# A change to a kernel

A Trainium2 kernel in raw Bass. Each change is traced through the code before it is run; then its result is given, and at the end why.

## The inputs

From the reference program:

~~~python
D_MODEL = 1024
BATCH = 1
SEQ = 2048
DEPTH = 1
HEAD_DIM = 64
N_HEADS_A = 8
N_HEADS_B = 8
WIDTH_A = N_HEADS_A * HEAD_DIM
WIDTH_B = N_HEADS_B * HEAD_DIM
MIX_WIDTH = WIDTH_A + WIDTH_B
IN_SIZES = (WIDTH_A, WIDTH_A, WIDTH_A, WIDTH_B, WIDTH_B, WIDTH_B, MIX_WIDTH)
IN_COLS = sum(IN_SIZES)
DILATED_CONFIGS = ((128, 1), (512, 4), (2048, 16))
BLK = 128
N_BUCKETS = 32
MAX_DISTANCE = 2048
LN_EPS = 1e-5
DEEPNORM_ALPHA = (2.0 * DEPTH) ** 0.25
DEEPNORM_BETA = (8.0 * DEPTH) ** -0.25
kernel_name = "hybrid_dilated_stickbreaking_deepnorm"
_drawn_inputs = setup_inputs
def setup_inputs(seed: int = 0) -> dict:
    key = jax.random.key(seed)
    ks = jax.random.split(key, 10)
    x = jax.random.normal(ks[0], (BATCH, SEQ, D_MODEL), jnp.float32)
    ln0_g = 1.0 + 0.02 * jax.random.normal(ks[1], (D_MODEL,), jnp.float32)
    ln0_b = 0.02 * jax.random.normal(ks[2], (D_MODEL,), jnp.float32)
    col_scale = np.ones((IN_COLS,), np.float32)
    offs = np.concatenate([[0], np.cumsum(IN_SIZES)])
    col_scale[offs[2]:offs[3]] = DEEPNORM_BETA
    col_scale[offs[5]:offs[6]] = DEEPNORM_BETA
    w_in = (jax.random.normal(ks[3], (DEPTH, D_MODEL, IN_COLS), jnp.float32)
            * (D_MODEL ** -0.5) * jnp.asarray(col_scale))
    w_out = (jax.random.normal(ks[4], (DEPTH, MIX_WIDTH, D_MODEL), jnp.float32)
             * (MIX_WIDTH ** -0.5) * DEEPNORM_BETA)
    b_out = 0.02 * jax.random.normal(ks[5], (DEPTH, D_MODEL), jnp.float32)
    ln_g = 1.0 + 0.02 * jax.random.normal(ks[6], (DEPTH, D_MODEL), jnp.float32)
    ln_b = 0.02 * jax.random.normal(ks[7], (DEPTH, D_MODEL), jnp.float32)
    rel_bias = 0.5 * jax.random.normal(ks[8], (N_BUCKETS, N_HEADS_A), jnp.float32)
    return {"x": x, "ln0_g": ln0_g, "ln0_b": ln0_b, "w_in": w_in, "w_out": w_out,
            "b_out": b_out, "ln_g": ln_g, "ln_b": ln_b, "rel_bias": rel_bias}
def setup_inputs(seed=0):
    import zlib
    import numpy as np
    out = dict(_drawn_inputs(seed))
    spreads = {}
    factors = {'ln0_b': 2.73, 'b_out': 3.228, 'ln_g': 2.74, 'ln_b': 2.868, 'rel_bias': 8.0}
    for name, (base, spread) in spreads.items():
        noise = np.random.default_rng([zlib.crc32(name.encode()), seed]).standard_normal(out[name].shape)
        drawn = base * np.exp(spread * noise) if base else spread * noise
        out[name] = __import__('jax').numpy.asarray(drawn.astype(out[name].dtype))
    for name, factor in factors.items():
        out[name] = (out[name] * factor).astype(out[name].dtype)
    return out
~~~

## The kernel

This version passes the check below. Parts that the changes do not touch are left out, as marked.

~~~python
from contextlib import ExitStack
import numpy as np
import concourse.bass as bass
from concourse import mybir
F32 = mybir.dt.float32
F32R = mybir.dt.float32r
ALU = mybir.AluOpType
ACT = mybir.ActivationFunctionType
T = 2048
D = 1024
DH = 64
HEADS = 8
# ... lines 13 to 15 left out
P = 128
KD = D // P
TB = T // P
CH = 512
NCH = T // CH
QB = CH // P
# ... lines 22 to 62 left out
class Memory:
# ... lines 64 to 66 left out
    def sb(self, name, shape, dtype=F32):
        return self.stack.enter_context(self.nc.sbuf_tensor(name, shape, dtype))
    def ps(self, name, shape=(P, CH)):
        return self.stack.enter_context(self.nc.psum_tensor(name, list(shape), F32))
    def ring(self, name, n, shape, dtype=F32):
        return [self.sb(f"{name}{i}", shape, dtype) for i in range(n)]
    def banks(self, name, n):
        return [self.ps(f"{name}{i}") for i in range(n)]
    def sems(self, name, n):
        return [self.sem(f"{name}{i}") for i in range(n)]
    def sem(self, name):
        self.semaphores.append(self.stack.enter_context(self.nc.semaphore(name)))
        return self.semaphores[-1]
SEGMENTS = (("qk", 3 * WIDTH, 2 * WIDTH, 8), ("vb", 5 * WIDTH, 0, 4), ("va", 2 * WIDTH, 0, 4),
            ("gate", GATE_COL + WIDTH, WIDTH, 4), ("qk", 0, 0, 8), ("gate", GATE_COL, 0, 4))
TILES = [(kind, row + P * j, j) for kind, _, row, tiles in SEGMENTS for j in range(tiles)]
W_TILES = 20
A_TILES = len(TILES) - W_TILES
HALF = KD // 2
PASSES = 2
LEAD = 4
PAIRS = (W_TILES - LEAD) // 2
PRODUCTS = 7
RING = 9
SUMS = 7
# ... lines 92 to 98 stand in the diff
    BANK = (0, 1, 2, 3, 0, 1, 3)
    T2_, T1_, T3_, T4_ = range(4)
# ... lines 101 to 117 stand in the diff
        if kind in ("vb", "va"):
            V_INDEX[n] = len(V_INDEX)
    V_RESULTS = list(V_INDEX)
# ... lines 121 to 126 stand in the diff
        return PER_PASS * p + LEAD * chunk + t
    def led(p, s, t):
        return p * (STEPS * LEAD + PRODUCTS * PAIRS) + s * LEAD + t + 1
    def made(p, i, r):
        return p * (STEPS * LEAD + PRODUCTS * PAIRS) + STEPS * LEAD + PRODUCTS * i + r + 1
# ... lines 132 to 139 left out
        elif i in VALUE_PAIRS:
# ... lines 141 to 147 left out
    def block_split(p, i, r):
        return p * (LEAD + PRODUCTS * PAIRS) + LEAD + PRODUCTS * i + SPLIT_ORDER.index(r) + 1
    def slot_of(p, e):
        return (p * (2 * LEAD + PRODUCTS * PAIRS) + e) % RING
    def emptied(p, e):
        e -= RING
        if e < 0:
            if p == 0:
                return 0
            p, e = p - 1, e + 2 * LEAD + PRODUCTS * PAIRS
        if e < 2 * LEAD:
# ... lines 159 to 173 stand in the diff
        g_col = m.sb("g_col", [P, KD])
# ... lines 175 to 185 stand in the diff
        F, p1, tin = spare[:5], spare[5], spare[6:]
        x_loaded = m.sems("x_loaded", 2 * QB)
# ... lines 188 to 191 left out
        xh_done, tp_done = m.sem("xh_done"), m.sem("tp_done")
        shift_step, shift_done, x_first_done = m.sem("shift_step"), m.sem("shift_done"), m.sem("x_first_done")
# ... lines 194 to 200 stand in the diff
        first_done, second_done = m.sem("first_done"), m.sem("second_done")
# ... lines 202 to 208 stand in the diff
            s = slot_of(p, e) * HALF
            return slice(s, s + HALF)
        def f_tile(p, i, c):
            return F[{C11: 0, C21: 1 + i % 2, C12: 3, C22: 4}[c]]
        def source(n):
            p, rest = divmod(n, PER_PASS)
            if rest < 2 * LEAD:
                chunk, t = divmod(rest, LEAD)
# ... lines 217 to 219 left out
        def values_ready(n):
            p, rest = divmod(n, PER_PASS)
            i, c = divmod(rest - 2 * LEAD, 4)
            return sum_done, summed(p, i, WHOLE[c])
        def toe_row(c):
# ... lines 225 to 237 stand in the diff
            elif kind == "gate":
# ... lines 239 to 245 stand in the diff
                            va_d[1][j, :, ch, :].rearrange("(b p) x -> p b x", p=P),
                            va_d[2][j, cols, :].rearrange("(b p) x -> p b x", p=P)):
                    sp.dma_start(dst, src).then_inc(done, 16)
        def close(sp, c):
# ... lines 250 to 265 stand in the diff
        def _(sp):
            def load_x(n):
# ... lines 268 to 279 stand in the diff
            for t in range(LEAD):
                load_lead(t)
            for n in range(QB):
                load_x(QB + n)
            sp.wait_ge(rb_set, 2)
            sp.dma_start(rb[0:N_BUCKETS, :], rel_bias).then_inc(rb_loaded, 16)
            for p in range(PASSES):
                if p > 0:
                    sp.wait_ge(second_done, result(p - 1, PAIRS - 1, C22) + 1)
# ... lines 289 to 325 stand in the diff
                            return
                if p + 1 < PASSES:
                    for c in (C12, C21, C22):
                        store(sp, result(p, PAIRS - 1, c))
        @block.gpsimd
        def _(pool):
            def root(n):
                chunk, m = divmod(n, QB)
# ... lines 334 to 336 left out
                if chunk % 2 == 0:
                    if chunk > 0 and m == 0:
                        pool.wait_ge(x_first_done, QB * (chunk // 2))
                    pool.tensor_scalar(shift[:, m:m + 1], mv[:, n, 0:1], -1.0, None, ALU.mult).then_inc(shift_step, 1)
# ... lines 341 to 369 left out
        def _(pe):
            def transposes(p, s):
                chunk, k = 2 * p + s // KD, K_OF[s]
# ... lines 373 to 395 left out
            def lead(p, s):
                chunk, k = s // KD, K_OF[s]
# ... lines 398 to 418 left out
            def product(p, i, r):
# ... lines 420 to 432 left out
                last.then_inc(used, 1)
            def transpose_values(n):
                v = V_INDEX[n]
                if KIND[n] == "vb":
                    pe.wait_ge(tin_done, V_VB.index(n) + 1)
                    src = tin[V_VB.index(n) % 2]
                else:
# ... lines 440 to 447 stand in the diff
                    pe.wait_ge(second_done, early(n // PER_PASS, 1, LEAD - 1) + 1)
                for b in range(QB):
                    last = pe.transpose(vtp[v % V_SLOTS][:, b * P:(b + 1) * P], src[:, b * P:(b + 1) * P], ident[:])
                last.then_inc(vtp_done, 1)
            V_VB = [n for n in V_RESULTS if KIND[n] == "vb"]
            pe.wait_ge(ident_step, 2)
            for p in range(PASSES):
# ... lines 455 to 457 left out
                for s in range(STEPS):
                    lead(p, s)
                    if s + T_SLOTS < STEPS:
                        transposes(p, s + T_SLOTS)
                for i in range(PAIRS):
                    for r in range(PRODUCTS):
                        product(p, i, r)
                        if r == 4 and i in VALUE_PAIRS:
# ... lines 466 to 476 stand in the diff
        def _(act):
# ... lines 478 to 480 left out
            def high_lead(p, t):
                act.wait_ge(lead_loaded[t], 16 * (p + 1))
                if p > 0:
                    act.wait_ge(used, emptied(p, 2 * t + 1))
                s = slot_of(p, 2 * t) * HALF
# ... lines 486 to 492 stand in the diff
                    src = sums[r].rearrange("p (k c) -> p k c", k=HALF)
                if p > 0 or i > 0 or r != A11:
                    act.wait_ge(used, emptied(p, 2 * LEAD + PRODUCTS * i + r))
                act.activation(w_hi[:, w_block(p, 2 * LEAD + PRODUCTS * i + r), :], src, ACT.Copy).then_inc(w_hi_done, 1)
            def produce(p, s):
                chunk, k = s // KD, K_OF[s]
                act.wait_ge(tp_done, STEPS * p + s + 1)
                if p > 0 and s == 0:
                    act.wait_ge(h_stored, 16 * H_PIECES)
                    act.wait_ge(used, made(p - 1, PAIRS - 1, S1))
                if p > 0 and s == HALF:
                    act.wait_ge(used, made(p - 1, PAIRS - 1, PRODUCTS - 1))
                whole = full[(k < HALF) == (chunk == 1)][:, k, :]
                act.activation(whole, tp[s % T_SLOTS][:], ACT.Identity,
                               scale=g_col[:, k:k + 1], bias=b_col[:, k:k + 1]).then_inc(full_done, 1)
                act.wait_ge(full_done, STEPS * p + s + 1)
                act.activation(h_hi[chunk][:, k, :], whole, ACT.Copy).then_inc(hi_done, 1)
            def high_t(p, j, which):
# ... lines 511 to 515 left out
                act.activation(h_hi[tile][:, k + j, :], full[tile - 2][:, k + j, :], ACT.Copy).then_inc(t_hi_done, 1)
            def copy_p1(p, i):
                act.wait_ge(used, made(p, i, 0))
                if i > 0:
                    act.wait_ge(sum_done, summed(p, i - 1, U2))
# ... lines 521 to 542 stand in the diff
                    act.activation(hi, src, ACT.Sigmoid).then_inc(first_done, 1)
            def norm_first(n):
                m = n % QB
                act.wait_ge(shift_done, QB * (n // (2 * QB)) + m + 1)
                act.activation(x_even[m][:], x_even[m][:], ACT.Identity, scale=rstd[:, n:n + 1], bias=shift[:, m:m + 1]) \
                    .then_inc(x_first_done, 1)
# ... lines 549 to 552 left out
            for p in range(PASSES):
# ... lines 554 to 575 left out
                for i in range(PAIRS):
                    for r in range(PRODUCTS):
# ... lines 578 to 600 left out
                        else:
                            if r == 0:
                                high_block(p, i, S4)
                                high_block(p, i, S2)
                            if r == 1:
                                high_block(p, i, S1)
# ... lines 607 to 626 stand in the diff
                            produce(p + 1, 0)
                            produce(p + 1, 1)
            first(result(PASSES - 1, PAIRS - 1, C21))
        @block.vector
        def _(dve):
            V_VB = [n for n in V_RESULTS if KIND[n] == "vb"]
            def moments(n):
                dve.wait_ge(x_loaded[n % (2 * QB)], 16 * (n // (2 * QB) + 1))
                for half in range(2):
                    last = dve.bn_stats(stats[n % 2][:, 6 * half:6 * half + 6],
                                        x_tile(n)[:, half * CH:(half + 1) * CH])
                last.then_inc(stats_done, 1)
                dve.wait_ge(stats_done, n + 1)
                dve.bn_aggr(mv[:, n, :], stats[n % 2][:]).then_inc(mv_done, 1)
# ... lines 641 to 649 left out
            def low_block(p, i, r):
                dve.wait_ge(w_hi_done, block_split(p, i, r))
                if r in (A11, A12, A22):
                    src = raw[r == A22][:, 0:HALF, :] if r == A11 else raw[r == A22][:, HALF:KD, :]
                else:
                    src = sums[r].rearrange("p (k c) -> p k c", k=HALF)
                s = w_block(p, 2 * LEAD + PRODUCTS * i + r)
                dve.tensor_tensor(w_lo[:, s, :], src, w_hi[:, s, :].bitcast(F32), ALU.subtract).then_inc(w_split, 1)
            def low_h(p, s):
                chunk, k = s // KD, K_OF[s]
# ... lines 660 to 680 left out
            def weigh(p, i, which):
                n = 4 * (PAIRS * p + i)
# ... lines 683 to 689 stand in the diff
                elif which == S1:
                    dve.wait_ge(s_done, n + 1)
                    dve.tensor_tensor(sums[S1], a21, a22, ALU.add).then_inc(s_done, 1)
                elif which == S2:
                    dve.wait_ge(s_done, n + 2)
                    dve.tensor_tensor(sums[S2], sums[S1], a11, ALU.subtract).then_inc(s_done, 1)
                else:
                    dve.wait_ge(s_done, n + 3)
                    dve.tensor_tensor(sums[S4], a12, sums[S2], ALU.subtract).then_inc(s_done, 1)
# ... lines 699 to 735 left out
            def second(n):
                kind = KIND[n]
                dve.wait_ge(first_done, n + 1)
# ... lines 739 to 753 stand in the diff
                else:
                    last = dve.tensor_tensor(lo, src, hi, ALU.mult)
                last.then_inc(second_done, 1)
# ... lines 757 to 759 left out
            for p in range(PASSES):
# ... lines 761 to 800 left out
                for i in range(PAIRS):
                    last_of_pass = p + 1 < PASSES and i == PAIRS - 1
                    for r in range(PRODUCTS):
# ... lines 804 to 807 left out
                        if r == 4:
# ... lines 809 to 816 stand in the diff
                            combine(p, i, SUM12)
                        if i == 0:
                            if r == 0:
                                low_block(p, 0, A12)
# ... lines 821 to 838 left out
                            if r == 4:
                                low_t(p, 2, T3_)
                                low_t(p, 3, T3_)
                                low_block(p, 0, S3)
# ... lines 843 to 848 stand in the diff
                        else:
                            if r == 0:
# ... lines 851 to 853 left out
                                low_block(p, i, S4)
                                low_block(p, i, S2)
                            if r == 1:
                                low_block(p, i, S1)
# ... lines 858 to 876 stand in the diff
                            differences(result(p, i - 1, (C12, C21, C22)[r]))
                        if PAIR_KIND[i] == "vb" and r == 3:
# ... lines 879 to 884 stand in the diff
            combine(PASSES - 1, PAIRS - 1, SUM21)
# ... lines 886 to 892 stand in the diff
        self.last_first, self.last_second = last_first, last_second
        self.weights_split = weights_split
        self.used, self.made = used, made
        self.sums, self.vend_stored, self.stores = sums, vend_stored, stores
# ... lines 897 to 901 left out
class HeadTiles:
    QK_LOADS = 5
    FIRST_LOADS = NCH * QK_LOADS
    def __init__(self, nc, stack, h_hi, h_lo, h_last):
        m = Memory(nc, stack)
        hi, lo = h_hi[:].rearrange("p k c -> p (k c)"), h_lo[:].rearrange("p k c -> p (k c)")
        last = h_last[:].rearrange("p k c -> p (k c)")
# ... lines 909 to 917 left out
        for tiles, name in ((self.k_both, "k_both"), (self.q_hi2, "q_hi2"), (self.q_lo0, "q_lo0")):
# ... lines 919 to 930 left out
        for dst, src in pairs:
# ... lines 932 to 934 left out
    def load_qk(self, sp, qk_hi_d, qk_lo_d, head, par, loaded, cols=slice(0, T)):
# ... lines 936 to 946 left out
def stick_phase(nc, block, front, heads, a_stored, y_stored, h_hi, h_lo, w_tiles, h_d, qk_hi_d, qk_lo_d, gate_d, dv_d, vend_d,
# ... lines 948 to 950 left out
    STEPS = len(UNITS) * QB
# ... lines 952 to 954 left out
    W_SLOTS, Z_SLOTS, T_SLOTS, PART_SLOTS, Q_SLOTS = 12, 2, 2, 4, 3
# ... lines 956 to 959 left out
    FIRST = KD * 3
    H_PIECES = 4
# ... lines 962 to 967 left out
    def deal():
# ... lines 969 to 977 left out
        done, out = 0.227 * FIRST, []
# ... lines 979 to 986 left out
    def a_group(a):
        kind, row, _ = TILES[W_TILES + a % A_TILES]
# ... lines 989 to 992 left out
    with ExitStack() as stack:
# ... lines 994 to 1011 left out
        for slot in range(Q_SLOTS):
# ... lines 1013 to 1015 left out
        st = m.ring("st_a", 2, [P, 2 * CH])
# ... lines 1017 to 1039 left out
        def store_a(sp, a):
            kind, row, ch = a_group(a)
            cols = slice(ch * CH, (ch + 1) * CH)
            sp.wait_ge(a_second, a + 1)
            hi, lo = st[a % 2][:, 0:CH], st[a % 2][:, CH:2 * CH]
# ... lines 1045 to 1053 left out
        def _(sp):
# ... lines 1055 to 1063 left out
            def load_q(n):
                if n >= Q_SLOTS:
                    sp.wait_ge(z_done, LAST[n - Q_SLOTS] + 1)
                h, g = divmod(n, NCH)
                row, cols = Q_ROW + h * DH, slice(g * CH, (g + 1) * CH)
                for dst, src in ((q_hi2[n % Q_SLOTS][0:DH, :], qk_hi_d), (q_hi2[n % Q_SLOTS][DH:P, :], qk_hi_d),
                                 (q_lo0[n % Q_SLOTS][0:DH, :], qk_lo_d)):
                    sp.dma_start(dst.bitcast(F32), src[row:row + DH, cols]).then_inc(q_loaded[n % Q_SLOTS], 16)
# ... lines 1072 to 1087 left out
            def load_h(ch, piece):
                sp.wait_ge(a_done, A_TILES * (ch - 1))
                part, piece = divmod(piece, H_PIECES)
                ks = slice(piece * KD // H_PIECES, (piece + 1) * KD // H_PIECES)
                tile = (h_hi, h_lo)[part][ch % 2]
                sp.dma_start(tile[:, ks, :].bitcast(F32), h_d[ch - 2, part, :, ks, :]).then_inc(h_loaded[ch % 2], 16)
# ... lines 1094 to 1101 left out
                heads.load_bias(sp, toe_d, 0, 0)
            later = {}
# ... lines 1104 to 1110 stand in the diff
            for c in range(NCH):
                plan(10 + 6 * c, load_k, 1, c)
                plan(13 + 6 * c, load_dv, 1, c)
# ... lines 1114 to 1136 left out
            sp.wait_ge(front.used, front.made(PASSES - 1, last - 1, PRODUCTS - 1))
            load_k(0, 0)
            load_k(0, 1)
            sp.wait_ge(*front.weights_split)
            load_wa(0)
            load_wa(1)
            sp.wait_ge(front.used, front.made(PASSES - 1, last, 3))
# ... lines 1144 to 1154 stand in the diff
            front.settle(sp)
            sp.dma_start(ends[:], vend_d.rearrange("(h d) b -> d h b", d=DH)).then_inc(ends_loaded, 16)
# ... lines 1157 to 1163 left out
        def _(pool):
            def split_wa(a):
                pool.wait_ge(wa_loaded[a % 2], 16 * (a // 2 + 1))
                if a >= 2:
                    pool.wait_ge(a_done, a - 1)
                pool.tensor_copy(wa_hi[a % 2][:], wa_raw[a % 2][:]).then_inc(wa_hi_done, 1)
# ... lines 1170 to 1175 stand in the diff
            split_wa(1)
            pool.wait_ge(wa_split, 2)
            pool.wait_ge(front.used, front.made(PASSES - 1, PAIRS - 1, 5))
            for slot in range(Q_SLOTS):
                pool.memset(q_lo0[slot][DH:P, :].bitcast(F32), 0.0).then_inc(q_zeros_set, 1)
# ... lines 1181 to 1211 left out
        def _(pe):
# ... lines 1213 to 1250 left out
            def project(steps):
                for step in steps:
                    a, rest = divmod(step, KD * 3)
                    k, part = divmod(rest, 3)
# ... lines 1255 to 1279 left out
        def _(act):
# ... lines 1281 to 1297 left out
            def first(a):
# ... lines 1299 to 1301 left out
                hi = st[a % 2][:, 0:CH]
# ... lines 1303 to 1320 left out
        def _(dve):
# ... lines 1322 to 1349 left out
            def second(a):
                dve.wait_ge(a_first, a + 1)
                hi, lo = st[a % 2][:, 0:CH], st[a % 2][:, CH:2 * CH]
# ... lines 1353 to 1378 left out
def dilated_phase(nc, block, stick, heads, tail, w_out, qk_hi_d, qk_lo_d, gate_d, va_d, toe_d, ident, y_d):
    TURN_HEADS = 2
    PAIRS = HEADS // TURN_HEADS
    NTILE = TB
    ORDER = (2, 1, 0)
# ... lines 1384 to 1386 left out
    def make_bunches():
        out = []
        for c in ORDER:
            tiles, size = tiles_of(c), (4 if c == 2 else 2)
# ... lines 1391 to 1400 left out
    STEPS = TURN_HEADS * NB
    PER_BANK = CH // DH
# ... lines 1403 to 1408 left out
    NEG_SLOTS, SCORE_SLOTS, PART_SLOTS = 2, 4, 8
    BANKS_AFTER = [[bank for bank in range(OBANKS)
                    if bank in [bank_of(t[0], t[1]) for t in bunch if t[1] % PER_BANK == PER_BANK - 1]] for bunch, _ in BUNCHES]
    with ExitStack() as stack:
# ... lines 1413 to 1431 left out
        s_done, min_done, exp_done = m.sem("s_done"), m.sem("min_done"), m.sem("exp_done")
# ... lines 1433 to 1614 left out
        def _(act):
# ... lines 1616 to 1625 left out
            def take_out(it, par, bank, b):
                n = par * OBANKS + bank
                act.wait_ge(pv_done, PART_SLOTS + at(it, STEPS, b + 1))
                c, part = ORDER[bank // (NTILE // PER_BANK)], bank % (NTILE // PER_BANK)
# ... lines 1630 to 1763 left out
class Tail:
    K_ORDER = (4, 5, 6, 7, 0, 1, 2, 3)
    FIRST, AHEAD, RAW = 3, 2, 3
    K_AHEAD = 4
    def __init__(self, nc, stack, heads, h_hi, h_lo):
# ... lines 1769 to 1777 left out
        hi, lo = h_hi[:].rearrange("p k c -> p (k c)"), h_lo[:].rearrange("p k c -> p (k c)")
# ... lines 1779 to 1790 left out
        self.raw_loaded, self.y_loaded = m.sems("wo_raw_loaded", self.RAW), m.sem("y_ahead_loaded")
# ... lines 1792 to 1813 left out
def output_phase(nc, block, banks, tail, x, mv_all, rstd_all, y_d, w_out, ident, ln0_g, ln0_b, b_out, ln_g, ln_b, out):
    FIRST, AHEAD, RAW, K_ORDER, K_AHEAD = tail.FIRST, tail.AHEAD, tail.RAW, tail.K_ORDER, tail.K_AHEAD
# ... lines 1816 to 1821 left out
    Y_SLOTS = 2
    SPLIT_BEHIND = {n: n + FIRST + 1 for n in range(1, 5)}
    SPLIT_BEHIND.update({n: n + FIRST for n in range(6, TB - FIRST)})
    with ExitStack() as stack:
# ... lines 1826 to 1880 left out
        def _(sp):
            def load_y(n):
                if n >= FIRST + Y_SLOTS:
                    sp.wait_ge(y_split, n - FIRST - Y_SLOTS + 1)
                slot, cols = n % Y_SLOTS, slice(n * P, (n + 1) * P)
# ... lines 1886 to 1889 left out
            def load_x(n):
                if n >= FIRST:
                    sp.wait_ge(sum_done, HALVES * (n - FIRST + 1))
                sp.dma_start(base[n % FIRST], x[n * P:(n + 1) * P, :]).then_inc(x_loaded[n % FIRST], 16)
# ... lines 1894 to 2149 left out
def build(nc, x, ln0_g, ln0_b, w_tiles, w_out, b_out, ln_g, ln_b, rel_bias, onehot, mask, out):
# ... lines 2151 to 2154 left out
    va_d = [nc.dram_tensor("va1_d", [HEADS // 2, P, TB, 2 * DH], F32),
            nc.dram_tensor("va4_d", [HEADS // 2, CH, NCH, 2 * DH], F32),
            nc.dram_tensor("va16_d", [HEADS // 2, T, 2 * DH], F32)]
# ... lines 2158 to 2160 left out
    h_d = nc.dram_tensor("h_d", [2, 2, P, KD, CH], F32)
    with ExitStack() as stack:
# ... lines 2163 to 2165 left out
        stack.enter_context(nc.sbuf_tensor("gap_before_h", [P, 16], F32))
        toe_sent = Memory(nc, stack).sem("toe_sent")
        with ExitStack() as held:
            h_hi = [held.enter_context(nc.sbuf_tensor("h_hi0", [P, KD, CH], F32R))]
# ... lines 2170 to 2203 left out
    x2, w_tiles = lay_out(x, w_in)
# ... lines 2205 to 2220 left out
~~~

## The check

Each version is built for the chip and then run in the instruction-level simulator with its race detector on. The run must end, and the outputs must be finite and agree with the reference within bounds. A version can fail by a data race, a semaphore race, a deadlock, NaN or inf, wrong values, a read of memory that it has not written, or a refusal by the build. The simulator fills memory that was never written with NaN and refuses most reads of bytes that still belong to an earlier tile.

## Change 1, to the kernel above

~~~diff
--- before.py
+++ after.py
@@ -92,7 +92,7 @@
 def front_phase(nc, block, x, w_tiles, ln_g, ln_b, rel_bias, onehot, toe_d, qk_hi_d, qk_lo_d, gate_d, va_d, dv_d,
                 vend_d, h_d, toe_sent, ident, mv, rstd, h_hi, h_lo, full, lead_raw):
     STEPS = 2 * KD
-    ST_SLOTS, T_SLOTS, V_SLOTS = 2, 2, 2
+    ST_SLOTS, T_SLOTS, V_SLOTS = 3, 2, 2
     K_OF = list(range(KD)) + [k for j in range(HALF) for k in (j, HALF + j)]
     A11, A12, S4, S2, S1, S3, A22 = range(PRODUCTS)
     OPERAND = ((0, 0), (0, HALF), (1, HALF), (2, HALF), (2, 0), (3, 0), (3, HALF))
@@ -101,17 +101,18 @@
     SUM11, U2, U4, U3, SUM22, SUM12, SUM21 = range(SUMS)
     T_PLACE = ((2, HALF), (2, 0), (3, 0), (3, HALF))
     T_OF = {S2: T2_, S1: T1_, S3: T3_, A22: T4_}
+    FIRST_TILE = (4, 12, 8, 6, 14, 10, 16, 18)
     RESULTS = []
     for p in range(PASSES):
         RESULTS += [(t, 2 * p) for t in range(LEAD)] + [(t, 2 * p + 1) for t in range(LEAD)]
         for i in range(PAIRS):
-            a, b = LEAD + 2 * i, LEAD + 2 * i + 1
+            a, b = FIRST_TILE[i], FIRST_TILE[i] + 1
             RESULTS += [(a, 2 * p), (a, 2 * p + 1), (b, 2 * p), (b, 2 * p + 1)]
     KIND = [TILES[t][0] for t, _ in RESULTS]
     PER_PASS = 2 * LEAD + 4 * PAIRS
     C11, C12, C21, C22 = range(4)
     WHOLE = {C11: SUM11, C12: SUM12, C21: SUM21, C22: SUM22}
-    PAIR_KIND = [TILES[LEAD + 2 * i][0] for i in range(PAIRS)]
+    PAIR_KIND = [TILES[FIRST_TILE[i]][0] for i in range(PAIRS)]
     VALUE_PAIRS = [i for i in range(PAIRS) if PAIR_KIND[i] in ("vb", "va")]
     V_INDEX = {}
     for n, kind in enumerate(KIND):
@@ -121,6 +122,18 @@
     VB_TILES = KIND.count("vb")
     VB_LAST = max(n for n, kind in enumerate(KIND) if kind == "vb")
     STORES = {"qk": 2, "gate": 1, "vb": 1, "va": 3}
+    SLOT, EARLIER, STORED = [], [], []
+    latest = [None] * ST_SLOTS
+    for n, kind in enumerate(KIND):
+        pair = (n % PER_PASS - 2 * LEAD) // 4
+        usable = 2 if kind == "vb" or pair >= PAIRS - 2 else 3
+        slot = min(range(usable), key=lambda k: -1 if latest[k] is None else latest[k])
+        SLOT.append(slot)
+        EARLIER.append(latest[slot])
+        STORED.append(16 * STORES[kind] + (0 if latest[slot] is None else STORED[latest[slot]]))
+        latest[slot] = n
+    ALL_STORED = [STORED[n] for n in latest]
+    HALF_STORED = max(STORED[n] for n in range(PER_PASS) if SLOT[n] == 2)
     def result(p, i, c):
         return PER_PASS * p + 2 * LEAD + 4 * i + c
     def early(p, chunk, t):
@@ -159,15 +172,13 @@
             return led(p, STEPS - 1 if e % 2 else STEPS - 2, e // 2)
         i, r = divmod(e - 2 * LEAD, PRODUCTS)
         return made(p, i, r)
-    def stored_by(n):
-        return 16 * sum(STORES[KIND[i]] for i in range(n % ST_SLOTS, n + 1, ST_SLOTS))
     with ExitStack() as stack:
         m = Memory(nc, stack)
         x_even = m.ring("x_sb", QB, [P, D])
         w_hi = m.sb("w_hi", [P, RING * HALF, P], F32R)
         w_lo = m.sb("w_lo", [P, RING * HALF, P], F32R)
         x_odd = m.ring("x_odd", QB, [P, D])
-        st = m.ring("st", ST_SLOTS, [P, 2 * CH])
+        st = m.ring("st", ST_SLOTS - 1, [P, 2 * CH])
         stats = m.ring("stats", 2, [P, 12])
         neg_half = m.sb("neg_half", [P, 1])
         shift = m.sb("shift", [P, QB])
@@ -175,11 +186,12 @@
         b_col = m.sb("b_col", [P, KD])
         rb = m.sb("rb", [N_BUCKETS + 1, HEADS])
         vend = m.sb("vend", [P, 4, TB])
+        st_low = m.sb("st_low", [P, CH])
         tp = m.banks("ln_tp", T_SLOTS)
         acc = m.banks("proj", 4)
         vtp = m.banks("vtp", V_SLOTS)
         EVEN_BANKS, ODD_BANKS = (vtp[0], vtp[1], acc[0], acc[1]), (acc[2], acc[3], vtp[0], vtp[1])
-        toe_ps = (tp[0], tp[1], vtp[0])
+        toe_ps = (tp[0], tp[1], tp[0])
         raw = [x_even[t][:].rearrange("p (k c) -> p k c", k=KD) for t in range(2)]
         sums = {S1: x_even[1][:, 0:CH], S2: x_even[2][:, 0:CH], S4: x_even[2][:, CH:D], S3: x_even[3][:, 0:CH]}
         spare = [x_odd[i // 2][:, (i % 2) * CH:(i % 2 + 1) * CH] for i in range(2 * QB)]
@@ -194,7 +206,7 @@
         full_done, hi_done, lo_done = m.sem("h_full_done"), m.sem("h_hi_done"), m.sem("h_lo_done")
         t13_done, t24_done, t_hi_done, t_lo_done = m.sem("t13_done"), m.sem("t24_done"), m.sem("t_hi_done"), m.sem("t_lo_done")
         toe_mm, toe_out = m.sem("toe_mm"), m.sem("toe_out")
-        lead_loaded, raw_loaded, s_done = m.sems("lead_loaded", LEAD), m.sem("raw_loaded"), m.sem("s_done")
+        lead_loaded, raw_loaded, s_done = m.sems("lead_loaded", LEAD), m.sems("raw_loaded", 2), m.sem("s_done")
         w_hi_done, w_split = m.sem("w_hi_done"), m.sem("w_split")
         used, p1_copied, sum_done = m.sem("used"), m.sem("p1_copied"), m.sem("front_sum_done")
         h_stored = m.sem("h_stored")
@@ -202,7 +214,9 @@
         tin_done, vtp_done = m.sem("tin_done"), m.sem("vtp_done")
         vend_done, vend_stored = m.sem("vend_done"), m.sem("vend_stored")
         st_stored = m.sems("st_stored", ST_SLOTS)
-        H_PIECES = 8
+        H_PIECES, H_STEP = 16, HALF // 2
+        H_TURN = {(0, 3): (1, 0), (0, 5): (1, H_STEP), (2, 3): (1, HALF), (3, 3): (1, HALF + H_STEP),
+                  (4, 1): (0, 0), (5, 3): (0, H_STEP), (6, 1): (0, HALF), (6, 4): (0, HALF + H_STEP)}
         def x_tile(n):
             return (x_even, x_odd)[n // QB % 2][n % QB]
         def w_block(p, e):
@@ -225,13 +239,17 @@
             return lead_raw[c // 2].rearrange("p k c -> p (k c)")[0:N_BUCKETS + 1, CH * (c % 2):CH * (c % 2) + TOE]
         def toe_result(c):
             return lead_raw[2 + c // 2].rearrange("p k c -> p (k c)")[0:HEADS, CH * (c % 2):CH * (c % 2) + TOE]
+        def st_hi(n):
+            return st[SLOT[n]][:, 0:CH] if SLOT[n] < 2 else x_even[3][:, CH:D]
+        def st_lo(n):
+            return st[SLOT[n]][:, CH:2 * CH] if SLOT[n] < 2 else st_low[:]
         def store(sp, n):
             t, ch = RESULTS[n]
             kind, row, j = TILES[t]
             cols = slice(ch * CH, (ch + 1) * CH)
             sp.wait_ge(second_done, n + 1)
-            done = st_stored[n % ST_SLOTS]
-            hi, lo = st[n % ST_SLOTS][:, 0:CH], st[n % ST_SLOTS][:, CH:2 * CH]
+            done = st_stored[SLOT[n]]
+            hi, lo = st_hi(n), st_lo(n)
             if kind == "qk":
                 sp.dma_start(qk_hi_d[row:row + P, cols], hi).then_inc(done, 16)
                 sp.dma_start(qk_lo_d[row:row + P, cols], lo).then_inc(done, 16)
@@ -239,7 +257,7 @@
                 sp.dma_start(gate_d[row:row + P, cols], lo).then_inc(done, 16)
             elif kind == "vb":
                 sp.dma_start(dv_d[cols, 2 * j:2 * j + 2, :].rearrange("(b p) h x -> p b (h x)", p=P),
-                             st[n % ST_SLOTS][:].rearrange("p (b y) -> p b y", b=QB)).then_inc(done, 16)
+                             st[SLOT[n]][:].rearrange("p (b y) -> p b y", b=QB)).then_inc(done, 16)
             else:
                 src = hi.rearrange("p (b x) -> p b x", b=QB)
                 for dst in (va_d[0][j, :, ch * QB:(ch + 1) * QB, :],
@@ -250,16 +268,15 @@
             store(sp, result(PASSES - 1, PAIRS - 1, c))
         def last_first(act):
             n = result(PASSES - 1, PAIRS - 1, C22)
-            act.wait_ge(st_stored[n % ST_SLOTS], stored_by(n - ST_SLOTS))
-            act.activation(st[n % ST_SLOTS][:, 0:CH], f_tile(PASSES - 1, PAIRS - 1, C22), ACT.Sigmoid).then_inc(first_done, 1)
+            act.wait_ge(st_stored[SLOT[n]], STORED[EARLIER[n]])
+            act.activation(st_hi(n), f_tile(PASSES - 1, PAIRS - 1, C22), ACT.Sigmoid).then_inc(first_done, 1)
         def last_second(dve):
             n = result(PASSES - 1, PAIRS - 1, C22)
             dve.wait_ge(first_done, n + 1)
-            dve.tensor_tensor(st[n % ST_SLOTS][:, CH:2 * CH], f_tile(PASSES - 1, PAIRS - 1, C22), st[n % ST_SLOTS][:, 0:CH],
-                              ALU.mult).then_inc(second_done, 1)
+            dve.tensor_tensor(st_lo(n), f_tile(PASSES - 1, PAIRS - 1, C22), st_hi(n), ALU.mult).then_inc(second_done, 1)
         def settle(sp):
             for slot in range(ST_SLOTS):
-                sp.wait_ge(st_stored[slot], stored_by(len(RESULTS) - ST_SLOTS + slot))
+                sp.wait_ge(st_stored[slot], ALL_STORED[slot])
             sp.wait_ge(vend_stored, 16)
             sp.wait_ge(h_stored, 16 * H_PIECES)
         @block.sync
@@ -268,12 +285,11 @@
                 sp.dma_start(x_tile(n)[:], x[n * P:(n + 1) * P, :]).then_inc(x_loaded[n % (2 * QB)], 16)
             def load_lead(t):
                 sp.dma_start(lead_raw[t], w_tiles[t]).then_inc(lead_loaded[t], 16)
-            def load_raw(i):
-                for t in range(2):
-                    sp.dma_start(raw[t], w_tiles[LEAD + 2 * i + t]).then_inc(raw_loaded, 16)
+            def load_raw(i, t):
+                sp.dma_start(raw[t], w_tiles[FIRST_TILE[i] + t]).then_inc(raw_loaded[t], 16)
             def store_h(chunk, k):
                 for part, tiles in enumerate((h_hi, h_lo)):
-                    sp.dma_start(h_d[chunk, part, :, k:k + HALF, :], tiles[chunk][:, k:k + HALF, :].bitcast(F32)) \
+                    sp.dma_start(h_d[chunk, part, :, k:k + H_STEP, :], tiles[chunk][:, k:k + H_STEP, :].bitcast(F32)) \
                         .then_inc(h_stored, 16)
             for n in range(QB):
                 load_x(n)
@@ -289,37 +305,48 @@
                     for n in range(QB):
                         load_x(QB * (2 * p + 1) + n)
                 sp.wait_ge(tp_done, STEPS * p + KD)
-                load_raw(0)
+                load_raw(0, 0)
+                load_raw(0, 1)
                 for t in range(LEAD):
                     store(sp, early(p, 0, t))
                 for i in range(PAIRS):
                     for r in range(PRODUCTS):
                         if i == 0 and r in (1, 2, 4, 6):
                             store(sp, early(p, 1, (1, 2, 4, 6).index(r)))
+                        if i < 2 and r == 1:
+                            sp.wait_ge(s_done, 4 * (PAIRS * p + i + 1))
+                            sp.wait_ge(w_split, block_split(p, i, A12))
+                            load_raw(i + 1, 0)
                         if r == (4 if i == 0 else 2) and i + 1 < PAIRS:
-                            sp.wait_ge(s_done, 4 * (PAIRS * p + i + 1))
                             sp.wait_ge(w_split, block_split(p, i, A22))
-                            load_raw(i + 1)
+                            load_raw(i + 1, 1)
+                        if r == 6 and 0 < i and i + 2 < PAIRS:
+                            sp.wait_ge(s_done, 4 * (PAIRS * p + i + 2))
+                            sp.wait_ge(w_split, block_split(p, i + 1, A12))
+                            load_raw(i + 2, 0)
                         for done, c in TURN.get((i, r - 1) if r else (i - 1, PRODUCTS - 1), ()):
                             store(sp, result(p, done, c))
                         if p == 0:
-                            if i == 0 and r == 5:
-                                store_h(1, 0)
-                            if i in (2, 3, 4) and r == 1:
-                                store_h(*((1, HALF), (0, 0), (0, HALF))[i - 2])
-                            if i == 1 and r == 3:
-                                sp.wait_ge(h_stored, 16 * 2)
+                            if (i, r) in H_TURN:
+                                store_h(*H_TURN[i, r])
+                            if i == 3 and r == 1:
+                                sp.wait_ge(h_stored, 16 * 4)
                                 for c in range(3):
                                     sp.dma_start(toe_row(c), onehot[:, c * TOE:(c + 1) * TOE]).then_inc(toe_loaded, 16)
                             if i == PAIRS - 2 and r == 3:
                                 sp.wait_ge(toe_sent, 16 * 3)
                                 for t in range(LEAD):
                                     load_lead(t)
+                            if i == PAIRS - 1 and r == 0:
+                                sp.wait_ge(s_done, 4 * PAIRS)
+                                sp.wait_ge(w_split, block_split(0, PAIRS - 1, A12))
+                                load_x(2 * QB)
                             if i == PAIRS - 1 and r == 2:
                                 sp.wait_ge(w_split, block_split(0, PAIRS - 1, S3))
-                                for n in range(QB):
+                                sp.wait_ge(st_stored[2], HALF_STORED)
+                                for n in range(1, QB):
                                     load_x(2 * QB + n)
-                        elif i == VALUE_PAIRS[2] and r == 5:
+                        elif i == PAIRS - 2 and r == 5:
                             sp.wait_ge(vend_done, VB_TILES)
                             sp.dma_start(vend_d.rearrange("(j p) b -> p j b", p=P), vend[:]).then_inc(vend_stored, 16)
                         if p + 1 == PASSES and i == PAIRS - 1 and r == 3:
@@ -440,8 +467,6 @@
                     p, rest = divmod(n, PER_PASS)
                     pe.wait_ge(*values_ready(n))
                     src = f_tile(p, *divmod(rest - 2 * LEAD, 4))
-                if v == 0:
-                    pe.wait_ge(toe_out, 3)
                 if v >= V_SLOTS:
                     pe.wait_ge(second_done, V_RESULTS[v - V_SLOTS] + 1)
                 if n == result(n // PER_PASS, VALUE_PAIRS[0], C11):
@@ -466,11 +491,13 @@
                             transpose_values(result(p, i, C11))
                         if i - 1 in VALUE_PAIRS and r in (1, 2, 3):
                             transpose_values(result(p, i - 1, (C12, C21, C22)[r - 1]))
-                        if p == 0 and i == 1 and r == 5:
+                        if p == 0 and i == 3 and r == 5:
                             pe.wait_ge(toe_loaded, 16 * 3)
                             pe.wait_ge(rb_loaded, 16)
-                            pe.wait_ge(second_done, early(0, 1, 2) + 1)
+                            pe.wait_ge(full_done, STEPS)
                             for c in range(3):
+                                if c == 2:
+                                    pe.wait_ge(toe_out, 1)
                                 pe.matmul(toe_ps[c][0:HEADS, 0:TOE], rb[:], toe_row(c), start=True, stop=True) \
                                     .then_inc(toe_mm, 1)
         @block.scalar
@@ -486,7 +513,7 @@
                 act.activation(w_hi[:, s:s + KD, :], lead_raw[t], ACT.Copy).then_inc(w_hi_done, 1)
             def high_block(p, i, r):
                 if r in (A11, A12, A22):
-                    act.wait_ge(raw_loaded, 32 * (PAIRS * p + i + 1))
+                    act.wait_ge(raw_loaded[r == A22], 16 * (PAIRS * p + i + 1))
                     src = raw[r == A22][:, 0:HALF, :] if r == A11 else raw[r == A22][:, HALF:KD, :]
                 else:
                     act.wait_ge(s_done, 4 * (PAIRS * p + i) + SUM_ORDER.index(r) + 1)
@@ -521,22 +548,22 @@
                 act.activation(p1, acc[0][:], ACT.Copy).then_inc(p1_copied, 1)
             def first(n):
                 kind = KIND[n]
-                if n >= ST_SLOTS:
-                    act.wait_ge(st_stored[n % ST_SLOTS], stored_by(n - ST_SLOTS))
+                if EARLIER[n] is not None:
+                    act.wait_ge(st_stored[SLOT[n]], STORED[EARLIER[n]])
                 if kind in ("vb", "va"):
                     v = V_INDEX[n]
                     act.wait_ge(vtp_done, v + 1)
                     if kind == "va":
-                        act.activation(st[n % ST_SLOTS][:, 0:CH // 2], vtp[v % V_SLOTS][:, 0:CH // 2], ACT.Copy) \
+                        act.activation(st_hi(n)[:, 0:CH // 2], vtp[v % V_SLOTS][:, 0:CH // 2], ACT.Copy) \
                             .then_inc(first_done, 1)
                         return
-                    dst = st[n % ST_SLOTS][:].bitcast(F32R).rearrange("p (q x) -> p q x", x=2 * DH)
+                    dst = st[SLOT[n]][:].bitcast(F32R).rearrange("p (q x) -> p q x", x=2 * DH)
                     src = vtp[v % V_SLOTS][:].rearrange("p (q d) -> p q d", d=DH)
                     act.activation(dst[:, :, 0:DH], src, ACT.Copy).then_inc(first_done, 1)
                     return
                 src, ready = source(n)
                 act.wait_ge(*ready)
-                hi = st[n % ST_SLOTS][:, 0:CH]
+                hi = st_hi(n)
                 if kind == "qk":
                     act.activation(hi.bitcast(F32R), src, ACT.Copy).then_inc(first_done, 1)
                 else:
@@ -607,20 +634,23 @@
                                 high_block(p, i, A22)
                             if r == (2 if p + 1 == PASSES or i + 1 < PAIRS else 1):
                                 high_block(p, i, S3)
-                        if i + 1 < PAIRS and r == (6 if i == 0 else 5):
+                        if i + 1 < PAIRS and r == (5 if i == 0 else 2):
                             high_block(p, i + 1, A11)
+                        if i + 1 < PAIRS and r == (6 if i == 0 else 3):
                             high_block(p, i + 1, A12)
                         if p + 1 < PASSES and i == PAIRS - 1:
                             if r in (2, 3, 5, 6):
                                 high_lead(p + 1, (2, 3, 5, 6).index(r))
                             if r in (4, 5):
-                                norm_first(QB * 2 * (p + 1) + 2 * (r - 4))
-                                norm_first(QB * 2 * (p + 1) + 2 * (r - 4) + 1)
+                                norm_first(QB * 2 * (p + 1) + r - 4)
+                            if r == 6:
+                                norm_first(QB * 2 * (p + 1) + 2)
+                                norm_first(QB * 2 * (p + 1) + 3)
                         for done, c in TURN.get((i, r), ()):
                             first(result(p, done, c))
-                        if p == 0 and i == 1 and r == 6:
-                            act.wait_ge(toe_mm, 3)
+                        if p == 0 and i == 3 and r == 6:
                             for c in range(3):
+                                act.wait_ge(toe_mm, c + 1)
                                 act.activation(toe_result(c), toe_ps[c][0:HEADS, 0:TOE], ACT.Copy,
                                                scale=1.0 / SCALE).then_inc(toe_out, 1)
                         if p + 1 < PASSES and i == PAIRS - 1 and r == 6:
@@ -683,7 +713,8 @@
                 a11, a12 = x_even[0][:, 0:CH], x_even[0][:, CH:D]
                 a21, a22 = x_even[1][:, 0:CH], x_even[1][:, CH:D]
                 if which == S3:
-                    dve.wait_ge(raw_loaded, 32 * (PAIRS * p + i + 1))
+                    for t in range(2):
+                        dve.wait_ge(raw_loaded[t], 16 * (PAIRS * p + i + 1))
                     if i > 0:
                         dve.wait_ge(w_split, block_split(p, i - 1, S3))
                     dve.tensor_tensor(sums[S3], a11, a21, ALU.subtract).then_inc(s_done, 1)
@@ -739,15 +770,15 @@
                 if kind in ("vb", "va"):
                     v = V_INDEX[n]
                     if kind == "va":
-                        dve.tensor_copy(st[n % ST_SLOTS][:, CH // 2:CH], vtp[v % V_SLOTS][:, CH // 2:CH]) \
+                        dve.tensor_copy(st_hi(n)[:, CH // 2:CH], vtp[v % V_SLOTS][:, CH // 2:CH]) \
                             .then_inc(second_done, 1)
                         return
-                    dst = st[n % ST_SLOTS][:].rearrange("p (q x) -> p q x", x=2 * DH)
+                    dst = st[SLOT[n]][:].rearrange("p (q x) -> p q x", x=2 * DH)
                     src = vtp[v % V_SLOTS][:].rearrange("p (q d) -> p q d", d=DH)
                     dve.tensor_tensor(dst[:, :, DH:2 * DH].bitcast(F32R), src, dst[:, :, 0:DH],
                                       ALU.subtract).then_inc(second_done, 1)
                     return
-                hi, lo = st[n % ST_SLOTS][:, 0:CH], st[n % ST_SLOTS][:, CH:2 * CH]
+                hi, lo = st_hi(n), st_lo(n)
                 src, _ = source(n)
                 if kind == "qk":
                     last = dve.tensor_tensor(lo.bitcast(F32R), src, hi, ALU.subtract)
@@ -809,8 +840,6 @@
                             combine(p, i, U2)
                         if r == 5:
                             combine(p, i, U4)
-                        if r == 6 and i == 0:
-                            low_block(p, 1, A11)
                         if r == 6:
                             combine(p, i, U3)
                             combine(p, i, SUM22)
@@ -843,6 +872,7 @@
                             if r == 5:
                                 for j in range(HALF):
                                     low_t(p, j, T4_)
+                                low_block(p, 1, A11)
                                 second(early(p, 1, 3))
                             if r == 6:
                                 low_block(p, 1, A12)
@@ -858,19 +888,16 @@
                                 low_block(p, i, A22)
                             if r == (1 if last_of_pass else 2):
                                 low_block(p, i, S3)
+                            if i + 1 < PAIRS and r == 2:
+                                low_block(p, i + 1, A11)
                             if i + 1 < PAIRS and r == 3:
-                                weigh(p, i + 1, S3)
-                                weigh(p, i + 1, S1)
-                            if i + 1 < PAIRS and r == 4:
-                                weigh(p, i + 1, S2)
-                                weigh(p, i + 1, S4)
-                            if i + 1 < PAIRS and r == 5:
-                                low_block(p, i + 1, A11)
                                 low_block(p, i + 1, A12)
                         if last_of_pass:
                             if r in (3, 4):
-                                moments(QB * 2 * (p + 1) + 2 * (r - 3))
-                                moments(QB * 2 * (p + 1) + 2 * (r - 3) + 1)
+                                moments(QB * 2 * (p + 1) + r - 3)
+                            if r == 5:
+                                moments(QB * 2 * (p + 1) + 2)
+                                moments(QB * 2 * (p + 1) + 3)
                             if r in (2, 3, 5, 6):
                                 low_lead(p + 1, (2, 3, 5, 6).index(r))
                         if i - 1 >= 0 and PAIR_KIND[i - 1] == "vb" and r in (0, 1, 2):
@@ -879,6 +906,12 @@
                             differences(result(p, i, C11))
                         for done, c in TURN.get((i, r), ()):
                             second(result(p, done, c))
+                        if 0 < i and i + 1 < PAIRS and r == 4:
+                            weigh(p, i + 1, S3)
+                            weigh(p, i + 1, S1)
+                        if 0 < i and i + 1 < PAIRS and r == 5:
+                            weigh(p, i + 1, S2)
+                            weigh(p, i + 1, S4)
                         if last_of_pass and r == 6:
                             low_h(p + 1, 0)
                             low_h(p + 1, 1)
@@ -886,7 +919,7 @@
             second(result(PASSES - 1, PAIRS - 1, C21))
         return FrontEnd(m.semaphores, close, settle, last_first, last_second, (w_split, PASSES * (LEAD + PRODUCTS * PAIRS)), used,
                         made, (sum_done, SUMS * PASSES * PAIRS), (vend_stored, 16),
-                        [(st_stored[slot], stored_by(len(RESULTS) - ST_SLOTS + slot)) for slot in range(ST_SLOTS)])
+                        [(st_stored[slot], ALL_STORED[slot]) for slot in range(ST_SLOTS)])
 class FrontEnd:
     def __init__(self, spent, close, settle, last_first, last_second, weights_split, used, made, sums, vend_stored, stores):
         self.spent, self.close, self.settle = spent, close, settle
@@ -1104,7 +1137,6 @@
             def plan(s, what, *args):
                 later.setdefault(s, []).append((what, args))
             plan(2, load_dv, 0, 1)
-            plan(4, load_q, 2)
             plan(6, load_k, 0, 3)
             plan(6, load_dv, 0, 2)
             plan(8, load_dv, 0, 3)
@@ -1144,11 +1176,14 @@
             load_q(0)
             front.close(sp, 0)
             sp.wait_ge(*front.vend_stored)
+            sp.wait_ge(*front.stores[2])
             sp.dma_start(ones_above[:], mask).then_inc(mask_loaded, 16)
             load_k(0, 2)
             sp.wait_ge(front.used, front.made(PASSES - 1, last, 5))
             load_q(1)
             front.close(sp, 1)
+            sp.wait_ge(front.used, front.made(PASSES - 1, last, 6))
+            load_q(2)
             front.close(sp, 2)
             load_wa(2)
             front.close(sp, 3)
@@ -1170,6 +1205,7 @@
                 pool.wait_ge(wa_hi_done, a + 1)
                 pool.tensor_tensor(wa_lo[a % 2][:], wa_raw[a % 2][:], wa_hi[a % 2][:].bitcast(F32),
                                    ALU.subtract).then_inc(wa_split, 1)
+            pool.wait_ge(*front.stores[2])
             pool.wait_ge(*front.weights_split)
             split_wa(0)
             pool.wait_ge(front.used, front.made(PASSES - 1, PAIRS - 1, 4))
~~~

### Trace

1. Hunks in order.
- `ST_SLOTS` 2 to 3: one more `st_stored` semaphore.
- `FIRST_TILE` reorders pairs; `RESULTS` and `PAIR_KIND` follow.
- `SLOT`, `EARLIER`, `STORED`, `ALL_STORED`, `HALF_STORED` replace `stored_by`.
- `st` stays two tiles; new `st_low` [128, 512]; `toe_ps[2]` becomes `tp[0]`.
- `raw_loaded` splits in two; `H_PIECES` 16, `H_STEP` 2, `H_TURN`.
- `st_hi`/`st_lo`: slot 2 is `x_even[3][:, CH:D]` plus `st_low`.
- `store`, `last_first`, `last_second` and `settle` are reindexed.
- SP: raw loads per tile, toe load at (3,1), `load_x(8)` early, vend store at i=6.
- PE: the `toe_out` 3 wait is removed; toe matmuls move to (3,5).
- ACT: `high_block` A11/A12 earlier, `norm_first` and toe copies moved.
- DVE: `low_block`, `weigh` and `moments` moved.
- stick phase: `load_q(2)` earlier; waits on `stores[2]` on SP and Pool.

2. Pair kinds. Tiles 0-7 are qk, 8-11 vb, 12-15 va, 16-19 gate. Pairs 0..7 are qk, va, vb, qk, va, vb, gate, gate. `VALUE_PAIRS` = [1,2,4,5]; PER_PASS = 8+32 = 40. The last vb result is C22 of pair 5, differenced by DVE at (6,2). SP waits on `vend_done` at (6,5), after that point, so the wait can be met.

3. Slots. For n=0..7, pair is -2 or -1, so usable is 3: slots 0,1,2,0,1,2,0,1. n=8..11 take 2,0,1,2 and n=12..15 take 0,1,2,0. The vb results 16..19 take 1,0,1,0. n=20..23 take 2,1,0,2; n=24..27 take 1,0,2,1; n=28..39 use slots 0 and 1 only. So `st[SLOT[n]]` for vb never sees index 2. Slot 2 in pass 0 holds n=2,5,8,11,14,20,23,26. `HALF_STORED` = 16·(2+2+2+2+3+2+2+3) = 288. Every reuse waits on `STORED[EARLIER[n]]`, and only one result per slot is in flight, so each count can be met in one way only. The last result, n=79, is in slot 0 or 1.

4. Slot 2 against the x tile. The first write is n=2, whose source exists only after the whole lead of chunk 0. That lead follows the transposes that read `x_even[3]`. In pass 1, n=40, 41, 42 take slots 2, 0, 1, because latest[2]=26 is the oldest. Is n=40 written while x tile 11 is still needed? `load_x(11)` is issued after `sp.wait_ge(st_stored[2], HALF_STORED)`, which covers the old store reads. n=40's source needs the chunk-2 lead results, which lie behind all eight chunk-2 transposes on PE, so the read of tile 11 comes first. `sums[S3]` uses columns 0:512 and is disjoint from slot 2's columns.

5. raw[0] reloads. The load for pair q sits at (0,1), (1,1), then (i,6) for q=i+2, i=1..5, which gives q=1,2,3..7. That is eight loads per pass including q=0, matching `16 * (PAIRS * p + i + 1)`. Readers of pair q-1's raw[0] are S3, S2, S4, A11 and A12. `s_done` ≥ 4(8p+q) covers the sums. `w_split` at `block_split(p, q-1, A12)` covers the two blocks, provided A11 and A12 are split first. `SPLIT_ORDER` is left out; the printed issue order stays A11 then A12.

6. Does the wait at (i,6) form a cycle? It needs `weigh(p,i+1,S4)` at DVE (i,5) and `low_block(p,i+1,A12)` at DVE (i,3). Those need raw[1] of pair i+1, issued at SP (i,2), and raw[0] of pair i+1, issued at SP (i-1,6). For i=1 that load is at (1,1), ahead of ACT's (1,2) use. At (1,1) SP needs A12 of pair 1, issued in DVE's pair-0 turns, and the pair-1 sums, issued at DVE (1,0), which need raw[1] from SP (0,4). All of these point backwards in turn order. Stores trail `second` by one turn as before.

7. raw[1] reloads lost the `s_done` wait. Could the load overwrite S1 while DVE reads it? For pair i, `s_done` ≥ 4(8p+i+1) was already waited on SP: at (0,1) for i=0, at (1,1) for i=1, and at (i-1,6) for i=2..6 (n=4(i-1+2)). `sums[S1]` lives in `x_even[1][:, 0:CH]` and is read by `low_block(S1)`. That block is issued before A22, and the wait is on the A22 split. The hazard is covered.

8. Ring waits for earlier blocks. `high_block(p,i+1,A11)` has e = 8+7(i+1). Subtracting 9 and then 8 gives 7i-2, which is `made(p,i-1,5)`. A12 needs `made(p,i-1,6)`. Both lie behind ACT's (i,2) and (i,3). For i=0, e=15 gives 6, a lead step, and that closes as well. ACT's order per pair stays A11, A12, then the rest, so the `w_hi_done` ordinals are unchanged; DVE's (0,5) A11 pairs with ACT's (0,5).

9. Moved `weigh`. S2 and S4 of pair i+1 are written at (i,5); the previous readers, `low_block(p,i,S4/S2)`, ran at (i,0). S1 needs raw[1], whose load waited on the A22 split. S3 keeps `w_split` at `block_split(p,i-1,S3)`. The `s_done` order S3, S1, S2, S4 is kept, so the n+1..n+3 waits hold.

10. `store_h`. There are 8 turns × 2 DMAs = 16 = `H_PIECES`, so the total is 256; k = 0,2,4,6 is covered for both chunks. The new store at (0,3) reads h[1][0:2]. It follows `store(early(p,1,..))` waits, which lie behind the complete lead, so the data exists. The toe load at (3,1) waits for `h_stored` ≥ 64. Issued before it are (0,3), (0,5) and (2,3), which is 6 DMAs and 96 in total. So 64 is two thirds of the issued total, where the old code waited 32 after exactly 2 DMAs had been issued.

11. Is 64 a well-defined value? The Trainium skill, "DMA: Bandwidth & Descriptors", states that completion is not FIFO and that a shared semaphore can reach a partial count through a later DMA's increments. The (0,3) and (0,5) groups have no `h_stored` wait between them and (2,3). The waits on `st_stored` are made by ACT, on other semaphores. The value 64 can therefore be made from (0,3)+(2,3), or from partial increments, while the (0,5) stores are still outstanding. No printed line orders the first four DMAs before the fifth and sixth. The wait can be met by different increments. If it guards memory shared by `lead_raw` and h, a data race follows; the allocation of `lead_raw` is left out.

12. Toe matmuls. `toe_ps` = tp[0], tp[1], tp[0]. `full_done` ≥ 16 covers the pass-0 readers of `tp`. c=2 waits for `toe_out` ≥ 1, ACT's copy of c=0, which waits on `toe_mm` ≥ 1. During that copy PE writes tp[1], a different bank, so there is no collision. The removed `toe_out` 3 wait guarded `vtp[0]`, which toe no longer uses. The pass-1 transposes into `tp` have their waits left out.

13. `load_x(8)` at (7,0) waits for `s_done` 32 and the pair-7 A12 split, which free `x_even[0]`. `moments` and `norm_first` keep the order 8..11. In the stick phase, the `stores[2]` waits use slot 2's final total. The alias lines behind `load_q(2)` are left out. Space grows by 2 KiB per partition; the total cannot be formed.

14. Weighing. No cycle was found, and slots, counts and banks close. The one open fault is `sp.wait_ge(h_stored, 16 * 4)` at pass 0, (3,1), with six DMAs already issued on that semaphore. It is structural and is reached on every run, early in pass 0. Any data race behind it comes after it. The forecast is a semaphore race, with a data race as the second possibility.

Verdict before the run: it fails with a semaphore race (chance of passing: 22 in 100).

### Result

The version passed the check. It also gave the right result on a Trainium2 chip.

## Why change 1 passed

A near version deadlocked:

~~~text
DeadlockException: Deadlock detected!
simulate(): machine quiescent with 12 timeline(s) still parked — deadlock:
  Core 0: PE waits for ACT, ACT waits for PE.
  The program has branches, so an instruction said to be still to come may never run.
  Core 0: PE is stuck at I-1253 (Matmult, kernel.py:501): toe_out (Sem131) is 0 and must be >= 1. ACT I-3189 (Activation, kernel.py:654) would add 1, but ACT is stuck at it; 2 more instructions would add to it.
  Core 0: ACT is stuck at I-3189 (Activation, kernel.py:654): toe_mm (Sem130) is 2 and must be >= 3. PE I-1253 (Matmult, kernel.py:501) would add 1, but PE is stuck at it.
[cut]
~~~

From that version to this one:

~~~diff
--- before.py
+++ after.py
@@ -650,6 +650,6 @@
                             first(result(p, done, c))
                         if p == 0 and i == 3 and r == 6:
-                            act.wait_ge(toe_mm, 3)
                             for c in range(3):
+                                act.wait_ge(toe_mm, c + 1)
                                 act.activation(toe_result(c), toe_ps[c][0:HEADS, 0:TOE], ACT.Copy,
                                                scale=1.0 / SCALE).then_inc(toe_out, 1)
~~~

The tightest new place is `toe_ps = (tp[0], tp[1], tp[0])`, where the third toe matmul reuses the first one's bank. PE therefore runs `pe.wait_ge(toe_out, 1)` before c=2, so ACT must copy c=0 without needing matmul 3. `act.wait_ge(toe_mm, c + 1)` inside the loop allows that. The near version had `act.wait_ge(toe_mm, 3)` before the loop, and its message shows the cycle: PE at I-1253 needs `toe_out` >= 1 (it is 0), ACT at I-3189 needs `toe_mm` >= 3 (it is 2). That rule comes from the code.

The wait `sp.wait_ge(h_stored, 16 * 4)` has six DMAs issued before it. At (1,6) SP waits `s_done` >= 12, which lies behind DVE's wait for `raw_loaded[t]` >= 48, and those loads were issued at (1,1) and (1,2), after the four h stores. The Trainium skill, "DMA: Bandwidth & Descriptors", says an engine's semaphore increment lands only after that engine's earlier writes, and a 128-partition DMA uses all 16 engines. So `h_stored` likely stands at 64 before the (2,3) stores are issued. No message confirms that this is the ordering the race detector used.

The trace in hindsight. Step 11 went wrong: "No printed line orders the first four DMAs before the fifth and sixth." Step 10's count (6 DMAs, 96) is right. Step 11 looked for waits on `h_stored`, set those on `st_stored` aside, did not follow the `raw_loaded` chain, and took "completion is not FIFO" as general. The page's example is a k=1 DMA after a k=16 one, and the same passage gives the strongly ordered increment per engine. Steps 5 and 6 had already handled the closing chain: `load_raw(i + 1, 0)` at (1,1) follows the (0,3) and (0,5) stores on SP, `weigh` waits `dve.wait_ge(raw_loaded[t], ...)` at 48, and SP waits `s_done` >= 12 at (1,6), before (2,3). Step 14's "structural and is reached on every run" falls with it, as does its second fault, the data race: the run reported none. Step 12 closed the bank reuse correctly. The other counts stand on recount.

To carry over. When a wait on a shared DMA semaphore is lower than the total issued, check whether a 128-partition DMA issued on the same queue after the counted ones was fully waited on, even through other engines, before the extra DMAs were issued. When a PSUM bank is reused within a loop, check that the reader's wait is per item and not for the whole group.
